# A change to a kernel

A Trainium2 kernel in Tile. Each change is traced through the code before it is run; then its result is given, and at the end why.

## The inputs

From the reference program:

~~~python
D_MODEL = 1024
BATCH = 1
SEQ = 128
DEPTH = 2
DEC_BATCH = 1
DEC_SEQ = 512
PAST_LEN = 128
GRID_W = 64
MIX_W = D_MODEL // 2
N_BRANCH = 3
A_HEADS = 4
A_HEAD_DIM = MIX_W // (2 * A_HEADS)
ROPE_THETA = 10000.0
Q_BLOCK = 128
B_HEADS = 4
B_VDIM = MIX_W // B_HEADS
B_KDIM = B_VDIM // 2
GLA_RANK = 16
GLA_TAU = 16.0
GLA_CHUNK = 32
S5_W = MIX_W
S5_GROUP = 16
S5_G = S5_W // S5_GROUP
S5_P = 64
FFN_DIM = -(-8 * D_MODEL // (3 * 256)) * 256
EPS = 1e-6
IN_WIDTHS = (MIX_W, MIX_W, MIX_W, B_HEADS * B_KDIM, B_HEADS * B_KDIM, MIX_W, MIX_W, 2 * GLA_RANK, S5_W, N_BRANCH * D_MODEL)
IN_DIM = sum(IN_WIDTHS)
kernel_name = "hybrid_diffattn_gla_s5_dit_step"
~~~

The reference program's inputs, by name, type and shape:

~~~text
x_prompt: float32 [1, 128, 1024]
x_sample: float32 [1, 512, 1024]
cache_diff_k: float32 [1, 2, 128, 4, 2, 64]
cache_diff_v: float32 [1, 2, 128, 4, 128]
state_gla: float32 [1, 2, 2, 4, 64, 128]
state_s5: float32 [1, 2, 2, 2, 32, 64]
c: float32 [1, 1024]
c_ctx: float32 [1024]
w_mod: float32 [2, 1024, 6144]
b_mod: float32 [2, 6144]
norm1_g: float32 [2, 1024]
norm2_g: float32 [2, 1024]
w_in: float32 [2, 1024, 6688]
diff_qn_g: float32 [2, 64]
diff_kn_g: float32 [2, 64]
diff_lam: float32 [2, 4, 64]
diff_subln_g: float32 [2, 128]
gla_wa2: float32 [2, 2, 16, 256]
gla_ba: float32 [2, 2, 256]
gla_on_g: float32 [2, 128]
s5_lam_re: float32 [2, 2, 32, 64]
s5_lam_im: float32 [2, 2, 32, 64]
s5_log_dt: float32 [2, 2, 32]
s5_b_re: float32 [2, 2, 32, 64, 16]
s5_b_im: float32 [2, 2, 32, 64, 16]
s5_c_re: float32 [2, 2, 32, 16, 64]
s5_c_im: float32 [2, 2, 32, 16, 64]
s5_d: float32 [2, 512]
s5_w_glu: float32 [2, 512, 1024]
s5_b_glu: float32 [2, 1024]
w_branch: float32 [2, 3, 512, 1024]
w_out: float32 [2, 1024, 1024]
w_ffn_gate: float32 [2, 1024, 2816]
w_ffn_up: float32 [2, 1024, 2816]
w_ffn_down: float32 [2, 2816, 1024]
~~~

## The kernel

This version passes the check below. Parts that the changes do not touch are left out, as marked.

~~~python
import math
from contextlib import ExitStack
import numpy as np
import concourse.bass as bass
import concourse.tile as tile
from concourse import mybir
from concourse._compat import with_exitstack
F32 = mybir.dt.float32
F32R = mybir.dt.float32r
U8 = mybir.dt.uint8
I32 = mybir.dt.int32
AF = mybir.ActivationFunctionType
ALU = mybir.AluOpType
AX = mybir.AxisListType
PSUM = bass.MemoryType.PSUM
DRAM = bass.MemoryType.DRAM
P = 128
L = 2
D = 1024
NP = 128
NS = 512
T = NP + NS
HT = T // 2
# ... lines 24 to 27 left out
SP_ = 82
RV = 1024 + 8 * SP_
RW = RV + 1280
# ... lines 31 to 37 left out
def tile_hybrid(ctx: ExitStack, tc: tile.TileContext, i: dict, o: dict):
    nc = tc.nc
    act, dve, pool, pe, sync = nc.scalar, nc.vector, nc.gpsimd, nc.tensor, nc.sync
    cp = ctx.enter_context(tc.tile_pool(name="cp", bufs=1))
    big = ctx.enter_context(tc.tile_pool(name="big", bufs=1))
    wp = ctx.enter_context(tc.tile_pool(name="wp", bufs=2))
    psd = ctx.enter_context(tc.tile_pool(name="psd", bufs=2, space=PSUM))
    psm = ctx.enter_context(tc.tile_pool(name="psm", bufs=2, space=PSUM))
    dr = ctx.enter_context(tc.tile_pool(name="dr", bufs=1, space=DRAM))
    pss = ctx.enter_context(tc.tile_pool(name="pss", bufs=1, space=PSUM))
    def ps_m(name):
        return psm.tile([P, 2, 512], F32, tag="m", name=name)
    def ps_t(name):
        return pss.tile([P, 2, 512], F32, tag="t", name=name)
    def flat(ps):
        return ps.rearrange("p a b -> p (a b)")
    def hs(hf):
        return slice(hf * HT, (hf + 1) * HT)
    def load(pool_, ap, name, dt=F32, tag=None, bufs=None):
# ... lines 57 to 64 left out
    x = big.tile([P, DC, T], F32, tag="xm", name="x0")
    sync.dma_start(x, i["xT"])
    vec = load(cp, i["vec"], "vec")
    ident = load(cp, i["ident"], "ident")
# ... lines 69 to 73 left out
    rope = cp.tile([P, 2, NS], F32, name="rope")
    def V(l, name, j=0, n=1):
        b = VEC[name][0] + j
        return vec[:, l, b:b + n]
# ... lines 78 to 95 left out
                    wt = (mp or wp).tile([P, 4, 256], F32, tag="raw", name=f"wm{l}_{r}_{kc}", bufs=8 if mp else 3)
# ... lines 97 to 126 left out
    def wload(ap, n, pool_=None):
        k = cnt[0]
        cnt[0] += 1
        raw = wp.tile([P, 1024], F32, tag="raw", name=f"raw{k}", bufs=3)
        sync.dma_start(raw[:, :n], ap)
        hi = (pool_ or wp).tile([P, 1024], F32R, tag="whi", name=f"whi{k}")
# ... lines 133 to 135 left out
    def dense_half(w, off, kcs, xh, xl, hf):
# ... lines 137 to 139 left out
        ps = psd.tile([P, 512], F32, tag="d", name=f"pd{k}")
        last = len(kcs) - 1
        for n, kc in enumerate(kcs):
            wh = hi[:, off + n * P:off + (n + 1) * P]
            wl = lo[:, off + n * P:off + (n + 1) * P]
            for j, (ww, xx) in enumerate(((wh, xh), (wh, xl), (wl, xh))):
                pe.matmul(ps[:, :HT], ww, xx[hf][:, kc, :], start=(n == 0 and j == 0), stop=(n == last and j == 2))
        return ps[:, :HT]
# ... lines 148 to 153 left out
        dense_mm(wload(ap, 1024), 0, list(range(8)), xh, xl, fn)
    def dense_group(pool_, items, xh, xl, pre, mid):
        ws = [wload(ap, 1024, pool_ if n < len(items) - 2 else None) for n, (ap, fn) in enumerate(items)]
        pre()
        for hf in range(2):
            for w, (ap, fn) in zip(ws, items):
                fn(hf, dense_half(w, 0, list(range(8)), xh, xl, hf))
            if hf == 0:
                mid()
# ... lines 163 to 169 stand in the diff
        k = n * nm
        v, y, t1 = (sm[0:w, j, 0:k] for j in range(3))
        dve.tensor_scalar_add(v, pc[0:w, 0:k], EPS)
        dve.tensor_scalar(y.bitcast(I32), v.bitcast(I32), -0.5, RSEED, op0=ALU.mult, op1=ALU.add)
        for _ in range(3):
# ... lines 175 to 180 stand in the diff
            else:
                for m in range(2):
                    pe.matmul(out[m * 64:m * 64 + 64, t * w:(t + 1) * w],
                              y[:, t * 2 + m:t * 2 + m + 1].to_broadcast([w, 64]), ident[0:w, 0:w],
                              start=True, stop=True, tile_position=(0, m * 64))
    def pair(name):
        return [[big.tile([P, DC, HT], F32R, tag=f"h{w}{hf}", name=f"h{w}{hf}{name}") for hf in range(2)] for w in "hl"]
    class Norm:
        def __init__(self, x, a, sh, name):
            self.x, self.a, self.sh, self.name = x, a, sh, name
            self.st = ExitStack()
            self.tp = self.st.enter_context(tc.tile_pool(name=f"n{name}", bufs=1, reuse_waits="tile", side="right"))
# ... lines 193 to 195 left out
        def stats(self, hf):
            x, tp, name = self.x, self.tp, self.name
            acc = tp.tile([P, HT], F32, tag="nacc", name=f"nacc{name}{hf}", bufs=2)
            for c in range(DC):
                if c == 0:
                    act.square(acc, x[:, c, hs(hf)])
                else:
                    sq = tp.tile([P, HT], F32, tag="nt", name=f"nsq{name}{c}{hf}", bufs=self.nb)
# ... lines 204 to 208 left out
        def apply(self, hf):
            a, sh, tp, name = self.a, self.sh, self.tp, self.name
            hh, hl = self.h[0][hf], self.h[1][hf]
# ... lines 212 to 234 left out
    def s5_tables(l, tb, tabs):
        R_d = dr.tile([8, P, RW], F32, name=f"R_d{l}")
        Z_d = dr.tile([32, 32, 240], F32, name=f"Z_d{l}")
# ... lines 238 to 243 left out
        def sm(name, n=32):
            return tb.tile([P, n], F32, tag="s_" + name, name=f"{name}_{l}", bufs=1)
# ... lines 246 to 286 left out
        for _ in range(3):
# ... lines 288 to 295 left out
        def double(X, k, n=None):
# ... lines 297 to 299 left out
        def powers(name, n, r, i_):
            X = tb.tile([P, 2, 32, n], F32, tag=name, name=f"{name}_{l}", bufs=1)
            pool.memset(X[:, 0, :, 0:1], 1.0)
            pool.memset(X[:, 1, :, 0:1], 0.0)
            dve.tensor_copy(X[:, 0, :, 1], r)
            dve.tensor_copy(X[:, 1, :, 1], i_)
            double(X, 1)
            double(X, 2)
            double(X, 4, min(4, n - 5))
            return X
# ... lines 310 to 312 left out
        E64 = tb.tile([P, 2, 32], F32, tag="E64", name=f"E64_{l}", bufs=1)
        cmul(E64[:, 0], E64[:, 1], E8[:, 0, :, 7], E8[:, 1, :, 7], E8[:, 0, :, 1], E8[:, 1, :, 1], tt[:, :, 0], dve, dve)
        PP = tb.tile([P, 2, 32, 10], F32, tag="PP", name=f"PP_{l}", bufs=1)
        pool.memset(PP, 0.0)
        PW = tb.tile([P, 2, 32, 8], F32, tag="PW", name=f"PW_{l}", bufs=1)
        for ri in range(2):
            act.copy(PP[0:64, ri, :, 0:9], PA[0:64, ri])
            act.copy(PP[64:P, ri, :, 1:10], PA[64:P, ri, :, ::-1])
            act.copy(PW[0:64, ri], PA[0:64, ri, :, 7::-1])
            act.copy(PW[64:P, ri], PA[64:P, ri, :, 0:8])
        yield
        for e in range(8):
            gs = slice(e * 4, e * 4 + 4)
            R = tb.tile([P, RW], F32, tag="R", name=f"R{l}_{e}", bufs=2)
            Wt = R[:, 0:1024]
            PH = R[:, 1024:RV].rearrange("p (a b c) -> p a b c", a=2, b=4)
            Vc = R[:, RV:].rearrange("p (g r x o) -> p g r x o", g=4, r=2, o=16)
            tp_ = tb.tile([P, 4, 8, 8], F32, tag="Z", name=f"tp{l}_{e}", bufs=1)
            for rows, w0, w1 in ((slice(0, 64), 17, 0), (slice(64, P), 0, 65)):
                def o64(j):
                    return PH[rows, j, :, w0:w0 + 64].rearrange("p g (a b) -> p g a b", a=8)
                def e1(j):
                    return E1[rows, j, gs, 0:8].unsqueeze(2).to_broadcast([64, 4, 8, 8])
                def e8(j):
                    return E8[rows, j, gs].unsqueeze(3).to_broadcast([64, 4, 8, 8])
                cmul(o64(0), o64(1), e8(0), e8(1), e1(0), e1(1), tp_[rows], dve, dve)
                for j in range(2):
                    act.copy(PH[rows, j, :, w0 + 64:w0 + 65], E64[rows, j, gs].unsqueeze(2))
                    act.copy(PH[rows, j, :, w1:w1 + 17], PH[rows, j, :, w0:w0 + 17])
            bcr = bc8[:, e]
            FBt = tb.tile([P, 2, 4, 32], F32, tag="FB", name=f"FB{l}_{e}", bufs=2)
            pool.memset(FBt[:, :, :, 16:32], 0.0)
            FB = FBt[:, :, :, 0:16]
            tm = tb.tile([P, 4, 10, 16], F32, tag="tm", name=f"tm{l}_{e}", bufs=2)
            tf = tm[:, :, 0, :]
            def fb(j):
                return f[:, j * 32 + e * 4:j * 32 + e * 4 + 4].unsqueeze(2).to_broadcast([P, 4, 16])
            cmul(FB[:, 0], FB[:, 1], bcr[:, 0], bcr[:, 1], fb(0), fb(1), tf, dve, dve)
            Wc = tb.tile([P, 4, 2, 8, 16], F32, tag="Wc", name=f"Wc{l}_{e}", bufs=2)
            def pw(t, n):
                return t.unsqueeze(3).to_broadcast([P, 4, n, 16])
            def mid(t, n):
                return t.unsqueeze(2).to_broadcast([P, 4, n, 16])
            cmul(Wc[:, :, 0], Wc[:, :, 1], pw(PW[:, 0, gs], 8), pw(PW[:, 1, gs], 8),
                 mid(FB[:, 0], 8), mid(FB[:, 1], 8), tm[:, :, 0:8], pool, pool)
            cr, ci = mid(bcr[:, 2], 10), mid(bcr[:, 3], 10)
            tv = tb.tile([P, 4, 10, 16], F32, tag="tm", name=f"tv{l}_{e}", bufs=2)
            dve.tensor_mul(Vc[:, :, 0], cr, pw(PP[:, 0, gs], 10))
            dve.tensor_mul(tv, ci, pw(PP[:, 1, gs], 10))
            dve.tensor_sub(Vc[:, :, 0], Vc[:, :, 0], tv)
            dve.tensor_mul(Vc[:, :, 1], cr, pw(PP[:, 1, gs], 10))
            dve.tensor_mul(tv, ci, pw(PP[:, 0, gs], 10))
            v1 = Vc[:, :, 1].rearrange("p g x o -> p g (x o)")
            dve.scalar_tensor_tensor(v1, v1, -1.0, tv.rearrange("p g x o -> p g (x o)"), op0=ALU.mult, op1=ALU.subtract)
            pt = ps_m(f"pwt{l}_{e}")
            for g in range(4):
                for ri in range(2):
                    pe.transpose(pt[:, g // 2, ((g % 2) * 2 + ri) * P:((g % 2) * 2 + ri + 1) * P],
                                 Wc[:, g, ri].rearrange("p s i -> p (s i)"), ident)
            act.copy(Wt, pt.rearrange("p a b -> p (a b)"))
            pool.dma_start(R_d[e], R)
            pk = ps_m(f"pk{l}_{e}")
            for ri in range(2):
                for g in range(4):
                    for d, rows, at in ((0, slice(0, 64), 0), (1, slice(64, P), 2)):
                        pe.matmul(pk[32 * g:32 * g + 32, d, 0:P], FBt[rows, ri, g, :],
                                  Vc[rows, g, ri, at:at + 8, :].rearrange("p x o -> p (x o)"),
                                  start=(ri == 0), stop=(ri == 1), tile_position=(64 * d, 32 * g))
            Z = tb.tile([P, 240], F32, tag="Z", name=f"Z{l}_{e}", bufs=1)
            act.copy(Z[:, 0:128], pk[:, 1, 0:128])
            act.copy(Z[:, 128:240], pk[:, 0, 16:128])
            dve.tensor_add(Z[:, 112:128], Z[:, 112:128], pk[:, 0, 0:16])
            pool.dma_start(Z_d[gs].rearrange("g i c -> (g i) c"), Z)
            yield
        for s in range(8):
            pool.dma_start(M_d[s * 16:(s + 1) * 16], Z_d[:, 0:16, (7 - s) * 16:(7 - s) * 16 + P].rearrange("g i c -> i g c"))
    def gla_chunk(l, c, hh, hl, gp, ld, r_sb, wa2, ob, kab, st=None):
        def tD(role, shape, bufs=1):
            return gp.tile(shape, F32, tag="g_" + role, name=f"{role}_{l}_{c}", bufs=bufs)
        def tU(role, name, bufs=2):
            return gp.tile([P, T], F32, tag="g_" + role, name=f"{name}_{l}_{c}", bufs=bufs)
        bcrc = tD("bcrc", [P, 2, T])
        qk = tD("qk", [P, 2, T])
        vf0 = tU("u", "vf0", 3)
        items = [(ld(2 + c), lambda hf, ps: act.copy(qk[:, 0, hs(hf)], ps)),
                 (ld(c), lambda hf, ps: act.mul(qk[:, 1, hs(hf)], ps, 0.125)),
                 (ld(4 + 2 * c), lambda hf, ps: act.copy(vf0[:, hs(hf)], ps))]
        if st:
            st(items)
        for d in range(2):
            j = d * 2 + c
            ps = ps_m(f"pla{l}_{j}")
            for hf in range(2):
                pe.matmul(ps[:, hf, :HT], wa2[32 * j:32 * j + 32, :], r_sb[32 * j:32 * j + 32, hf * HT:(hf + 1) * HT],
                          start=True, stop=True, tile_position=(32 * j, 0))
            ps = ps[:, :, :HT]
# ... lines 409 to 414 left out
            for t in range(5):
                ts_ = slice(t * P, (t + 1) * P)
                if d == 0:
                    dve.tensor_tensor_scan(bcrc[:, 0, ts_], ones, mn[:, ts_], 0.0, ALU.mult, ALU.add)
                else:
                    dve.tensor_tensor_scan(bcrc[:, 1, ts_][:, ::-1], ones, mn[:, ts_][:, ::-1], 0.0, ALU.mult, ALU.add)
        if not st:
            for ap, fn in items:
                dense(ap, hh, hl, fn)
        vt = tD("vt", [P, 5, 256])
        for hd in range(2):
            vf = tU("u", "vf1", 3) if hd else vf0
            if hd:
                dense(ld(5 + 2 * c), hh, hl, lambda hf, ps: act.copy(vf[:, hs(hf)], ps))
            pt = flat(ps_t(f"pvt{l}_{c}_{hd}"))
            for t in range(5):
                pe.transpose(pt[:, t * P:(t + 1) * P], vf[:, t * P:(t + 1) * P], ident)
# ... lines 432 to 438 stand in the diff
            act.activation(dec[:, d, :].unsqueeze(2), ends[d], AF.Exp, scale=1.0 / 16)
        act.activation(XD, XD, AF.Exp, scale=1.0 / 16)
        pool.tensor_mul(XD, XD, qk[:, 0:1, :].to_broadcast([P, 2, T]))
        kdT = tD("ka", [P, 2, 5, P], kab)
        for d in range(2):
            pt = flat(ps_t(f"pkd{l}_{c}_{d}"))
            for t in range(5):
                pe.transpose(pt[:, t * P:(t + 1) * P], XD[:, d, t * P:(t + 1) * P], ident)
            act.copy(kdT[:, d], pt[:, :T].rearrange("p (t e) -> p t e", t=5))
        S = tD("S", [P, 2, 5, P])
        sync.dma_start(S[:, 0, 1, :], i["sgla"][l, :, 0, c, :])
        sync.dma_start(S[:, 1, 4, :], i["sgla"][l, :, 1, c, :])
        for stp in range(4):
            pS = ps_t(f"pS{l}_{c}_{stp}")
            for d in range(2):
                t = (0, 1, 2, 3)[stp] if d == 0 else (0, 4, 3, 2)[stp]
                for hd in range(2):
                    pe.matmul(pS[hd * 64:hd * 64 + 64, d, 0:P], kdT[:, d, t, hd * 64:hd * 64 + 64],
                              vt[:, t, hd * P:(hd + 1) * P], start=True, stop=True, tile_position=(0, hd * 64))
                if stp == 0:
                    act.copy(S[:, d, 0, :], pS[:, d, 0:P])
                    sync.dma_start(o["gla"][l, d, :, c, :], S[:, d, 0, :])
                else:
                    nx = t + 1 if d == 0 else t - 1
                    dve.scalar_tensor_tensor(S[:, d, nx, :], S[:, d, t, :], dec[:, d, t:t + 1], pS[:, d, 0:P],
                                             op0=ALU.mult, op1=ALU.add)
        at = tD("ka", [P, 5, 2, P], kab)
        for lev in range(8):
            if l == 0:
                step("m0b")
# ... lines 469 to 475 stand in the diff
                rb = rv[:, :, 1, 0:1].to_broadcast([P, nb, h])
                dve.tensor_sub(kx[:, :, 0], rf, bv[:, :, 0])
                dve.tensor_sub(qx[:, :, 1], bv[:, :, 1], rf)
                dve.tensor_sub(qx[:, :, 0], rv[:, :, 0], rb)
                dve.tensor_sub(kx[:, :, 1], rb, rv[:, :, 1])
                act.activation(X, X, AF.Exp, scale=1.0 / 16)
                pool.tensor_mul(X[:, 0], X[:, 0], qk[:, 0])
                dve.tensor_mul(X[:, 1], X[:, 1], qk[:, 1])
                km, qm = X[:, 0], X[:, 1]
            else:
                q2 = tU("u", "q2", 3)
                act.mul(q2, qk[:, 1], 2.0)
# ... lines 488 to 495 stand in the diff
                dst = at[:, tg[0]:tg[-1] + 1].rearrange("p t r k -> p r t k")
                if lev == 0:
                    act.copy(dst, src)
# ... lines 499 to 505 stand in the diff
            rows = slice(hd * 64, hd * 64 + 64)
            bgs = tU("bg", f"bg{hd}", 1)
            def bgf(hf, ps):
                act.activation(bgs[:, hs(hf)], ps, AF.Tanh, scale=0.5)
                dve.scalar_tensor_tensor(bgs[:, hs(hf)], bgs[:, hs(hf)], 1.0, ps, op0=ALU.add, op1=ALU.mult)
            dense(ld(8 + 2 * c + hd), hh, hl, bgf)
            po = ps_m(f"po{l}_{c}_{hd}")
            for t in (1, 2, 3, 4, 0):
                dst = po[:, 0, (t - 1) * P:t * P] if t else po[:, 1, 0:P]
                ts_ = slice(t * P, (t + 1) * P)
                pe.matmul(dst, vt[:, t, hd * P:(hd + 1) * P], at[:, t, hd, :], start=True, stop=(t == 0))
                if t:
                    for d in range(2):
                        pe.matmul(dst, S[rows, d, t, :], qE[rows, d, ts_], start=False, stop=(d == 1))
            sq = tU("u", f"sq{hd}", 3)
            act.square(sq[:, 0:NP], po[:, 1, 0:P])
            act.square(sq[:, NP:T], po[:, 0, :])
            pn = flat(ps_t(f"pn{l}_{c}_{hd}"))
            rstd(sq, P, 5, 1, 3, f"g{l}_{c}_{hd}", pn)
            rs = tU("u", f"rs{hd}", 3)
            dve.tensor_mul(rs, bgs, pn[:, :T])
            on = V(l, "on")
            k = 2 * c + hd
            obf = ob[:, k, :]
            dve.scalar_tensor_tensor(obf[:, 0:NP], po[:, 1, 0:P], on, rs[:, 0:NP], op0=ALU.mult, op1=ALU.mult)
            dve.scalar_tensor_tensor(obf[:, NP:T], po[:, 0, :], on, rs[:, NP:T], op0=ALU.mult, op1=ALU.mult)
    def att_raw(l, h, w, hh, hl, araw, ld):
# ... lines 533 to 566 stand in the diff
        segs = [(kn, 0, NP, 0, 0)] if qt == 0 else [(ck[:, h], 0, NP, 0, 0), (kn, NP, 192, 0, NP), (kn, HT, HT, 1, 0)]
        E, st = [], ap_.tile([P, 8], F32, tag="st", name=f"st{l}_{h}_{qt}", bufs=3)
        for m in range(2):
            rows = slice(m * 64, m * 64 + 64)
            pS = ps_m(f"ps{l}_{h}_{qt}_{m}")
            for src, a, n, bank, off in segs:
                pe.matmul(pS[:, bank, off:off + n], qn[rows, q0:q0 + P], src[rows, a:a + n], start=True, stop=True)
            e = ap_.tile([P, T], F32, tag="a_E", name=f"E{qt}{m}_{l}_{h}", bufs=4)
            if qt == 0:
                sv, ev = pS[:, 0, 0:NP], e[:, 0:NP]
            else:
                sv, ev = pS[:, :, :HT], h2(e)
            dve.reduce_max(st[:, m:m + 1], sv, axis=AX.X if qt == 0 else AX.XY)
            dve.tensor_scalar_mul(st[:, m:m + 1], st[:, m:m + 1], -0.125)
            act.activation(ev, sv, AF.Exp, scale=0.125, bias=st[:, m:m + 1], accum_out=st[:, 2 + m:3 + m])
            E.append(e)
        return E, st
    def att_b(l, h, qt, ap_, qkv, cv, lamt, oT, ES):
        qn, kn, vt = qkv
        E, st = ES
        q0 = qt * P
        nk = NP if qt == 0 else T
        dve.reciprocal(st[:, 4:6], st[:, 2:4])
        dve.tensor_mul(st[:, 6:7], st[:, 5:6], lamt)
        dve.tensor_scalar_mul(E[1][:, :nk], E[1][:, :nk], st[:, 6:7])
        dve.scalar_tensor_tensor(E[0][:, :nk], E[0][:, :nk], st[:, 4:5], E[1][:, :nk], op0=ALU.mult, op1=ALU.add)
        pw = flat(ps_t(f"pw{l}_{h}_{qt}"))
        for t in range(nk // P):
            pe.transpose(pw[:, t * P:(t + 1) * P], E[0][:, t * P:(t + 1) * P], ident)
        WT = ap_.tile([P, T], F32, tag="a_WT", name=f"WT{qt}_{l}_{h}", bufs=1)
        act.copy(WT[:, :nk], pw[:, :nk])
        po = pw[:, 640:768]
        for t in range(nk // P):
# ... lines 600 to 607 stand in the diff
        dve.scalar_tensor_tensor(oT, oT, subg_of[l], pn[:, :T], op0=ALU.mult, op1=ALU.mult)
    subg_of = {}
    def s5_alloc(l, e, sp):
        Vt = sp.tile([P, 8, P], F32, tag="s_V", name=f"V{l}_{e}", bufs=2)
        M = sp.tile([P, 4, P], F32, tag="s_M", name=f"M{l}_{e}", bufs=2)
        PH = sp.tile([P, 2, 4, SP_], F32, tag="s_PH", name=f"PH{l}_{e}", bufs=2)
        W = sp.tile([P, 4, 2, P], F32, tag="s_W", name=f"W{l}_{e}", bufs=2)
        return W, PH, M, Vt
    def s5_load(e, tiles, tabs):
        W, PH, M, Vt = tiles
        sync.dma_start(W.rearrange("p a b c -> p (a b c)"), tabs[0][e, :, 0:1024])
        sync.dma_start(PH.rearrange("p a b c -> p (a b c)"), tabs[0][e, :, 1024:RV])
    def s5_load2(e, tiles, tabs):
        W, PH, M, Vt = tiles
        sync.dma_start(M, tabs[1][:, e * 4:e * 4 + 4, :])
        sync.dma_start(Vt, tabs[0][e, :, RV:].rearrange("p (g x) -> p g x", g=8)[:, :, 16:144])
    def s5_pre(l, e, sp, r8, tiles, ut, s0, fs):
        gs = slice(e * 4, e * 4 + 4)
        u = ut[e // 4][:, (e % 4) * 4:(e % 4) * 4 + 4, :]
        W, PH, M, Vt = tiles
        def tU(role, name, bufs=2):
            return sp.tile([P, 2, 4, SP_], F32, tag="s_" + role, name=f"{name}{l}_{e}", bufs=bufs)
        DEC = sp.tile([P, 4, SP_], F32, tag="s_DEC", name=f"DEC{l}_{e}", bufs=2)
        pool.tensor_mul(DEC, dmask.unsqueeze(1).to_broadcast([P, 4, SP_]),
                        r8[:, e * 4:e * 4 + 4].unsqueeze(2).to_broadcast([P, 4, SP_]))
        pd = ps_m(f"pds{l}_{e}")
        for g in range(4):
            for ri in range(2):
                pe.matmul(pd[:, ri, g * 81:(g + 1) * 81], W[:, g, ri, :], u[:, g, :], start=True, stop=True)
        pdv = pd[:, :, 0:324].rearrange("p r (g n) -> p r g n", g=4)
        dS = tU("dS", "dS")
        act.copy(dS[0:64, :, :, 1:17], pdv[0:64, :, :, 0:16])
# ... lines 640 to 662 stand in the diff
            op(H[hi, ri, :, 80::-1], P1[hi, ri, :, 0:81], P2[hi, 1 - ri, :, 0:81])
            op(fs[hi, ri, gs].unsqueeze(2), P1[hi, ri, :, 81:82], P2[hi, 1 - ri, :, 81:82])
        pool.tensor_copy(fs[lo, :, gs].unsqueeze(3), H[lo, :, :, 16:17])
        return u, H, M, Vt
    def s5_post(l, e, ctx_, ysb, y_d):
        u, H, M, Vt = ctx_
        py = flat(ps_t(f"py{l}_{e}"))
        for g in range(4):
            dst = py[:, g * 81:(g + 1) * 81]
            pe.matmul(dst, M[:, g, :], u[:, g, :], start=True, stop=False)
            for ri in range(2):
                mm = pe.matmul(dst, Vt[:, 2 * g + ri, :], H[:, ri, g, 0:81], start=False, stop=(ri == 1))
# ... lines 675 to 681 stand in the diff
        wsel = i["w_in"]
        def ld(j):
            return wsel[l, j]
        hh, hl = nm.h
        x = nm.x
        xsrc = i["xT"] if l == 0 else dr.tile([P, DC, T], F32, name=f"xs{l}")
        if l:
            pool.dma_start(xsrc, x)
        u_d = dr.tile([8, 512, 81], F32, name=f"u_d{l}")
        y_d = dr.tile([32, 16, 8, 81], F32, name=f"y_d{l}")
        lam_init = 0.8 - 0.6 * math.exp(-0.3 * l)
        with ExitStack() as st:
            lp = st.enter_context(tc.tile_pool(name=f"lp{l}", bufs=1, reuse_waits="tile"))
            lt = lp.tile([P, 8], F32, tag="lt", name=f"lt{l}")
            hv = lp.tile([P, 8], F32, tag="hv", name=f"hv{l}")
            dve.tensor_scalar_mul(hv, V(l, "bglu", 0, 8), 0.5)
            dve.tensor_scalar_mul(V(l, "on"), V(l, "on"), 0.5)
            dve.tensor_scalar_mul(lt[:, 5:6], V(l, "sub"), 1.0 - lam_init)
            subg_of[l] = lt[:, 5:6]
            mg = big.tile([P, DC, T], F32, tag="xm", name=f"mg{l}")
            ob = lp.tile([P, 4, 648], F32, tag="of", name=f"ob{l}")[:, :, 0:T]
# ... lines 703 to 714 left out
            def branch(r, ohl_, ds, first):
                for dp in ds:
                    w = wload(i["w_branch"][l, r, dp], 1024)
                    for s in range(2):
                        d = dp * 2 + s
                        if first:
                            dense_mm(w, s * 512, list(range(4)), *map(halves, ohl_), lambda hf, ps: dve.scalar_tensor_tensor(
                                mg[:, d, hs(hf)], mg[:, d, hs(hf)], 1.0, ps, op0=ALU.add, op1=ALU.mult))
                        else:
                            g = lp.tile([P, 8 * 81], F32, tag="G", name=f"G{l}_{r}_{d}", bufs=2)
                            gate(r, d, g)
                            def fin(hf, ps):
                                dve.scalar_tensor_tensor(g[:, hs(hf)], g[:, hs(hf)], 1.0, ps, op0=ALU.add, op1=ALU.mult)
                                pool.tensor_add(mg[:, d, hs(hf)], mg[:, d, hs(hf)], g[:, hs(hf)])
                            dense_mm(w, s * 512, list(range(4)), *map(halves, ohl_), fin)
            def ohl(pool_, name, tag="o"):
                return (pool_.tile([P, 4, T], F32R, tag=tag + "h", name=f"{tag}h{name}{l}"),
                        pool_.tile([P, 4, T], F32R, tag=tag + "l", name=f"{tag}l{name}{l}"))
# ... lines 733 to 735 left out
            def early():
# ... lines 737 to 740 left out
                if l == 0:
                    with tc.tile_pool(name=f"cw{l}", bufs=1, reuse_waits="tile") as cw:
# ... lines 743 to 755 left out
            def gla(gp, kab):
# ... lines 757 to 759 left out
                if l == 0:
                    dense(r_it[0], hh, hl, r_it[1])
                    gla_chunk(l, 0, hh, hl, gp, ld, r_sb, wa2, ob, kab)
                else:
                    with tc.tile_pool(name=f"gw{l}", bufs=2, reuse_waits="tile") as gw:
                        gla_chunk(l, 0, hh, hl, gp, ld, r_sb, wa2, ob, kab,
                                  lambda items: dense_group(gw, [r_it] + items, hh, hl, lambda: nm.stats(1), lambda: nm.apply(1)))
                if l > 0:
                    early()
                gla_chunk(l, 1, hh, hl, gp, ld, r_sb, wa2, ob, kab)
# ... lines 770 to 772 left out
                close_tabs()
            arp = st.enter_context(tc.tile_pool(name=f"ar{l}", bufs=1, reuse_waits="tile"))
            with tc.tile_pool(name=f"gp{l}", bufs=1, reuse_waits="tile") as gp:
                gla(gp, 2)
            if l == 0:
                drain("m0b")
            def araw(name):
                return arp.tile([P, T], F32, tag="araw", name=name, bufs=3)
# ... lines 781 to 790 stand in the diff
                ysb = lp.tile([P, 4, 648], F32, tag="of", name=f"ysb{l}").rearrange("p a (b n) -> p (a b) n", n=81)
                sync.dma_start(s0, i["ss5"][l])
                for q in range(2):
                    for s in range(8):
# ... lines 795 to 818 stand in the diff
                och = ohl(yp, "c", "oc")
                ydv = y_d.rearrange("g o t n -> (g o) t n")
                def y_chunk(c):
                    yc = yp.tile([P, 8, 81], F32, tag="yc", name=f"yc{l}_{c}", bufs=1)
                    tt = yp.tile([P, 8, 81], F32, tag="yt", name=f"yt{l}_{c}", bufs=2)
                    sync.dma_start(tt, u_d[:, c * P:(c + 1) * P, :].rearrange("s p n -> p s n"))
                    sync.dma_start(yc, ydv[c * P:(c + 1) * P])
                    ycf = yc.rearrange("p s n -> p (s n)")
                    t = tt.rearrange("p s n -> p (s n)")
                    dve.scalar_tensor_tensor(ycf, t, V(l, "s5d", c), ycf, op0=ALU.mult, op1=ALU.add)
                    act.square(t, ycf)
                    dve.tensor_scalar(t, t, 0.044715, 1.0, op0=ALU.mult, op1=ALU.add)
                    dve.tensor_mul(t, t, ycf)
                    act.activation(t, t, AF.Tanh, scale=0.7978845608028654)
                    dve.scalar_tensor_tensor(ycf, t, 1.0, ycf, op0=ALU.add, op1=ALU.mult)
                    hi_v = yh[0][:, c, :].rearrange("p (n s) -> p s n", s=8)
                    lo_v = yh[1][:, c, :].rearrange("p (n s) -> p s n", s=8)
                    for a, b, n in ((0, 0, 16), (16, 17, 64)):
                        act.copy(hi_v[:, :, a:a + n], yc[:, :, b:b + n])
                        dve.tensor_sub(lo_v[:, :, a:a + n], yc[:, :, b:b + n], hi_v[:, :, a:a + n].bitcast(F32))
                def glu_block(c):
                    w = wload(i["w_glu"][l, c], 1024)
                    t = yp.tile([P, 648], F32, tag="yt", name=f"gt{l}_{c}", bufs=2)
                    dense_mm(w, 512, list(range(4)), *map(halves, yh), lambda hf, ps: act.activation(
                        t[:, hs(hf)], ps, AF.Tanh, scale=0.25, bias=hv[:, 4 + c:5 + c]))
                    av = yp.tile([P, 648], F32, tag="yc", name=f"ga{l}_{c}", bufs=1)
                    def glu(hf, ps):
                        dve.tensor_scalar(av[:, hs(hf)], ps, 0.25, hv[:, c:c + 1], op0=ALU.mult, op1=ALU.add)
                        dve.scalar_tensor_tensor(av[:, hs(hf)], t[:, hs(hf)], 1.0, av[:, hs(hf)], op0=ALU.add, op1=ALU.mult)
                    dense_mm(w, 0, list(range(4)), *map(halves, yh), glu)
                    split(och[0][:, c, :], och[1][:, c, :], av[:, 0:T])
                oa = lp.tile([P, 4, 648], F32, tag="of", name=f"oa{l}")[:, :, 0:T]
                with tc.tile_pool(name=f"ap{l}", bufs=1, reuse_waits="tile") as ap_:
                    ck = load(ap_, i["ck"][l], f"ck{l}", tag="ck")
                    cv = load(ap_, i["cv"][l], f"cv{l}", tag="cv")
                    lv = ap_.tile([P, 2, 2, 64], F32, tag="lv", name=f"lv{l}")
                    sync.dma_start(lv.rearrange("p a b k -> p (a b) k"), i["lamv"][:, l])
                    dve.tensor_mul(lv[:, :, 0], lv[:, :, 0], lv[:, :, 1])
                    dve.reduce_sum(lt[:, 0:2], lv[:, :, 0], axis=AX.X)
                    act.activation(lt[:, 2:4], lt[:, 0:2], AF.Exp)
# ... lines 859 to 865 stand in the diff
                        if n + 1 < 20:
                            h1, q1 = units[n + 1]
# ... lines 868 to 876 stand in the diff
                        if h == 1 and qt < 2:
                            for c in ((0, 1), (2, 3))[qt]:
                                glu_block(c)
                        if n in (9, 12, 15, 18):
                            branch(2, och, ((9, 12, 15, 18).index(n),), False)
                oah = ohl(lp2, "a")
                split4(oah, oa)
                branch(0, oah, range(4), False)
# ... lines 885 to 888 left out
        x2 = big.tile([P, DC, T], F32, tag="xm", name=f"x2_{l}")
# ... lines 890 to 893 left out
        with tc.tile_pool(name=f"wo{l}", bufs=4, reuse_waits="tile") as wo:
# ... lines 895 to 897 left out
            for hf in range(2):
                for c in range(4, 8):
                    resid(x, c, hf, dense_half(ws[c - 4], 0, k8, mgh, mgl, hf), mod["g1"])
                if hf == 0:
                    nm = Norm(x, mod["a2"], mod["sh2"], f"b{l}")
                    nm.stats(0)
                    nm.apply(0)
        hh, hl = nm.h
        with tc.tile_pool(name=f"fp{l}", bufs=1, reuse_waits="tile") as fp:
            groups = [[0, 1]] + [list(range(2 + g * 4, 6 + g * 4)) for g in range(5)]
            for gi, grp in enumerate(groups):
# ... lines 909 to 925 left out
                if not gi:
                    with tc.tile_pool(name=f"fw{l}", bufs=2, reuse_waits="tile") as fw:
# ... lines 928 to 936 left out
                else:
                    ffn_fill(6)
                    with tc.tile_pool(name=f"wd{l}", bufs=4, reuse_waits="tile") as wd:
# ... lines 940 to 948 left out
        for _ in range(n):
            next(gens[name], None)
    def drain(name):
        for _ in gens[name]:
            pass
    def open_tabs(l):
        tb = tb_st.enter_context(tc.tile_pool(name=f"tb{l}", bufs=1, reuse_waits="tile", side="right"))
# ... lines 956 to 960 left out
    with tc.tile_pool(name="m0", bufs=1, reuse_waits="tile") as mp:
# ... lines 962 to 971 left out
        mraw = mp.tile([P, 1024], F32, tag="raw", name="mraw", bufs=8)
# ... lines 973 to 994 left out
    def first(l, x):
        mod = mod_of(l)
        nm = Norm(x, mod["a1"], mod["sh1"], f"a{l}")
# ... lines 998 to 1004 left out
    nm = run_layer(0, nm0, mod_of(0), tabs, fill0, ffn_fill, lambda x: first(1, x))
    y_out(run_layer(1, nm, mod_of(1), tabs, lambda: None, lambda gi: None, lambda x: y_out(x, 0)), 1)
def _blk(w):
    K, M = w.shape[-2:]
# ... lines 1009 to 1028 left out
    put("qn", np.tile(a["diff_qn_g"], (1, 2)).T[:, :, None])
    put("kn", np.tile(a["diff_kn_g"], (1, 2)).T[:, :, None])
# ... lines 1031 to 1104 left out
def _post(r):
    f = np.ascontiguousarray
    y = r["y"].transpose(2, 1, 0).reshape(T, D)
    dk = r["dk"].reshape(L, 4, 2, 64, NP).transpose(0, 4, 1, 2, 3)[None]
# ... lines 1109 to 1124 left out
~~~

## The check

Each version is built for the chip and then run in the instruction-level simulator with its race detector on. The run must end, and the outputs must be finite and agree with the reference within bounds. A version can fail by a data race, a semaphore race, a deadlock, NaN or inf, wrong values, a read of memory that it has not written, or a refusal by the build. The simulator fills memory that was never written with NaN and refuses most reads of bytes that still belong to an earlier tile. Tile gives a tile its slot at its first write; tiles of one tag take their slots in the order in which the code first writes them, while other ready work may be reordered; a deadlock over slots is found when the kernel is built. The race detector takes semaphore waits and drains, with what follows from them, as order. Queue order serves between TensorE's matmuls and transposes, except in the row-tile case below; on another engine it does not order a compute instruction's write after an earlier compute instruction's read, whatever the distance. It also counts as data races, when nothing orders them, two engines on one PSUM bank and 32-partition quadrant, reads included; two matmuls from different row tiles of one tiling mode into one bank and quadrant; and two Pool instructions in which different Q7 cores both read or both write the same 16 partitions, the cores being counted from each operand's start partition. A wait on an engine's compute instruction covers its earlier compute instructions. Most reads of SBUF or PSUM bytes last written under another tensor's name are refused, padding included.

## Change 1, to the kernel above

~~~diff
--- before.py
+++ after.py
@@ -163,7 +163,9 @@
     def h2(ap):
         return ap.rearrange("p (a b) -> p a b", a=2)
     def rstd(sq, w, n, nm, col, name, pt):
-        out, pc = pt[:, 0:n * w], pt[:, 1000:1010]
+        rstd_b(rstd_a(sq, w, n, nm, col, name, pt), w, n, nm, pt)
+    def rstd_a(sq, w, n, nm, col, name, pt):
+        pc = pt[:, 1000:1010]
         for t in range(n):
             pe.matmul(pc[0:w, t * nm:(t + 1) * nm], sq[:, t * w:(t + 1) * w], avg[:, col:col + nm], start=True, stop=True)
         sm = cp.tile([P, 3, 10], F32, tag="rsm", name="rsm" + name, bufs=2)
@@ -175,6 +177,9 @@
             dve.tensor_mul(t1, v, y)
             dve.scalar_tensor_tensor(t1, t1, -0.5, y, op0=ALU.mult, op1=ALU.mult)
             dve.scalar_tensor_tensor(y, t1, 1.5, y, op0=ALU.add, op1=ALU.mult)
+        return y
+    def rstd_b(y, w, n, nm, pt):
+        out = pt[:, 0:n * w]
         for t in range(n):
             if nm == 1:
                 pe.transpose(out[:, t * w:(t + 1) * w], y[:, t:t + 1].to_broadcast([w, P]), ident[0:w, 0:w])
@@ -432,7 +437,7 @@
             act.copy(vt[:, :, hd * P:(hd + 1) * P], pt[:, :T].rearrange("p (t e) -> p t e", t=5))
         b5 = bcrc.rearrange("p d (t k) -> p d t k", t=5)
         ends = (b5[:, 0, :, 127:128], b5[:, 1, :, 0:1])
-        XD = tD("X", [P, 2, T], 2)
+        XD = tD("X", [P, 2, T], 3)
         dec = gp.tile([P, 2, 5], F32, tag="dec", name=f"dec{l}_{c}", bufs=2)
         for d in range(2):
             dve.tensor_sub(XD[:, d].rearrange("p (t k) -> p t k", t=5), ends[d].to_broadcast([P, 5, P]), b5[:, d])
@@ -469,7 +474,7 @@
             if lev < 7:
                 h = LEVELS[lev]
                 nb = T // (2 * h)
-                X = tD("X", [P, 2, T], 2)
+                X = tD("X", [P, 2, T], 3)
                 bv, rv, kx, qx = (ap.rearrange("p (n w h) -> p n w h", w=2, h=h) for ap in
                                   (bcrc[:, 0], bcrc[:, 1], X[:, 0], X[:, 1]))
                 rf = bv[:, :, 0, h - 1:h].to_broadcast([P, nb, h])
@@ -488,8 +493,8 @@
                 km, qm = qk[:, 0], q2
             for tg in ((0, 1, 2), (3, 4)):
                 pa = ps_m(f"pa{l}_{c}_{lev}_{tg[0]}")
-                for r in range(2):
-                    for n, t in enumerate(tg):
+                for n, t in enumerate(tg):
+                    for r in range(2):
                         pe.matmul(pa[:, r, n * P:(n + 1) * P], km[r * 64:r * 64 + 64, t * P:(t + 1) * P],
                                   qm[r * 64:r * 64 + 64, t * P:(t + 1) * P], start=True, stop=True)
                 src = pa[:, :, 0:len(tg) * P].rearrange("p r (t k) -> p r t k", k=P)
@@ -499,7 +504,7 @@
                 else:
                     for r in range(2):
                         dve.copy_predicated(dst[:, r], masks[:, lev:lev + 1, :].to_broadcast([P, len(tg), P]), src[:, r])
-        qE = tD("qE", [P, 2, T])
+        qE = tD("X", [P, 2, T], 3)
         act.activation(qE, bcrc, AF.Exp, scale=1.0 / 16)
         pool.tensor_mul(qE, qE, qk[:, 1:2, :].to_broadcast([P, 2, T]))
         for hd in range(2):
@@ -533,34 +538,37 @@
         raw = araw(f"araw{l}_{h}_{w}")
         dense(ld(12 + w * 4 + h), hh, hl, lambda hf, ps: act.copy(raw[:, hs(hf)], ps))
         return raw
-    def att_pre(l, h, hh, hl, ap_, araw, ld, raws=None):
-        def tU(role, name, bufs=1):
-            return ap_.tile([P, T], F32, tag="a_" + role, name=f"{name}_{l}_{h}", bufs=bufs)
-        qkt = []
-        for w, gn in ((0, "qn"), (1, "kn")):
-            raw = raws[w] if raws else att_raw(l, h, w, hh, hl, araw, ld)
-            sq = tU("sq", f"sq{w}")
-            act.square(sq, raw)
-            pn = flat(ps_t(f"pqn{l}_{h}_{w}"))
-            rstd(sq, P, 5, 2, 0, f"q{l}_{h}_{w}", pn)
-            qn = tU("qn" if w == 0 else "kn", f"qn{w}", 2)
-            dve.scalar_tensor_tensor(qn, raw, V(l, gn), pn[:, :T], op0=ALU.mult, op1=ALU.mult)
-            if w == 1:
-                sync.dma_start(o["dk"][l, h], qn[:, 0:NP])
-            sw = tU("sq", f"sw{w}")
-            dve.stream_shuffle(sw[:, 0:NS], qn[:, NP:T], [j ^ 16 for j in range(32)])
-            dve.tensor_mul(sw[:, 0:NS], sw[:, 0:NS], rope[:, 1, :])
-            dve.tensor_mul(qn[:, NP:T], qn[:, NP:T], rope[:, 0, :])
-            dve.tensor_add(qn[:, NP:T], qn[:, NP:T], sw[:, 0:NS])
-            qkt.append(qn)
-        vraw = raws[2] if raws else att_raw(l, h, 2, hh, hl, araw, ld)
+    def att_qk(*args):
+        g = att_qk2(*args)
+        next(g)
+        return next(g)
+    def att_qk2(l, h, w, raw, pool_, sqp):
+        def tS(name):
+            return sqp.tile([P, T], F32, tag="a_sq", name=f"{name}{w}_{l}_{h}", bufs=1)
+        sq = tS("sq")
+        act.square(sq, raw)
+        pn = flat(ps_t(f"pqn{l}_{h}_{w}"))
+        y = rstd_a(sq, P, 5, 2, 0, f"q{l}_{h}_{w}", pn)
+        yield
+        rstd_b(y, P, 5, 2, pn)
+        qn = pool_.tile([P, T], F32, tag="a_kn" if w else "a_qn", name=f"qn{w}_{l}_{h}", bufs=1)
+        dve.scalar_tensor_tensor(qn, raw, V(l, "kn" if w else "qn"), pn[:, :T], op0=ALU.mult, op1=ALU.mult)
+        if w == 1:
+            sync.dma_start(o["dk"][l, h], qn[:, 0:NP])
+        sw = tS("sw")
+        dve.stream_shuffle(sw[:, 0:NS], qn[:, NP:T], [j ^ 16 for j in range(32)])
+        dve.tensor_mul(sw[:, 0:NS], sw[:, 0:NS], rope[:, 1, :])
+        pool.tensor_mul(qn[:, NP:T], qn[:, NP:T], rope[:, 0, :])
+        pool.tensor_add(qn[:, NP:T], qn[:, NP:T], sw[:, 0:NS])
+        yield qn
+    def att_v(l, h, vraw, pool_):
         sync.dma_start(o["dv"][l, h], vraw[:, 0:NP])
         pt = flat(ps_t(f"pavt{l}_{h}"))
         for t in range(5):
             pe.transpose(pt[:, t * P:(t + 1) * P], vraw[:, t * P:(t + 1) * P], ident)
-        vt = tU("vt", "vt", 2)
+        vt = pool_.tile([P, T], F32, tag="a_vt", name=f"vt_{l}_{h}", bufs=1)
         act.copy(vt, pt[:, :T])
-        return qkt[0], qkt[1], vt
+        return vt
     def att_a(l, h, qt, ap_, qkv, ck):
         qn, kn, vt = qkv
         q0 = qt * P
@@ -600,8 +608,8 @@
             vv = vt[:, t * P:(t + 1) * P] if (qt == 0 or t > 0) else cv[:, h * P:(h + 1) * P]
             pe.matmul(po, vv, WT[:, t * P:(t + 1) * P], start=(t == 0), stop=(t == nk // P - 1))
         act.copy(oT[:, q0:q0 + P], po)
-    def att_post(l, h, ap_, oT):
-        sq = ap_.tile([P, T], F32, tag="a_sq", name=f"sqo_{l}_{h}", bufs=1)
+    def att_post(l, h, sqp, oT):
+        sq = sqp.tile([P, T], F32, tag="a_sq", name=f"sqo_{l}_{h}", bufs=1)
         act.square(sq, oT)
         pn = flat(ps_t(f"pon{l}_{h}"))
         rstd(sq, P, 5, 1, 3, f"o{l}_{h}", pn)
@@ -640,23 +648,22 @@
         act.copy(dS[0:64, :, :, 18:82], pdv[0:64, :, :, 17:81])
         act.copy(dS[64:P, :, :, 81:65:-1], pdv[64:P, :, :, 0:16])
         act.copy(dS[64:P, :, :, 64:0:-1], pdv[64:P, :, :, 17:81])
-        dve.memset(dS[0:64, :, :, 0:1], 0.0)
-        dve.memset(dS[64:P, :, :, 65:66], 0.0)
-        dve.tensor_copy(dS[0:64, :, :, 17:18], s0[0:64, :, gs].unsqueeze(3))
-        dve.tensor_copy(dS[64:P, :, :, 0:1], s0[64:P, :, gs].unsqueeze(3))
-        P1, P2, H = tU("P1", "P1"), tU("P2", "P2"), tU("H", "H")
-        def rot():
-            fv = "p r g n -> p r (g n)"
-            for j, Pj in ((0, P1), (1, P2)):
-                dve.tensor_mul(Pj.rearrange(fv), dS.rearrange(fv),
-                               PH[:, j:j + 1].rearrange(fv).to_broadcast([P, 2, 4 * SP_]))
-        rot()
+        pool.memset(dS[0:64, :, :, 0:1], 0.0)
+        pool.memset(dS[64:P, :, :, 65:66], 0.0)
+        pool.tensor_copy(dS[0:64, :, :, 17:18], s0[0:64, :, gs].unsqueeze(3))
+        pool.tensor_copy(dS[64:P, :, :, 0:1], s0[64:P, :, gs].unsqueeze(3))
+        P1, P2, H = tU("P1", "P1", 1), tU("P2", "P2", 1), tU("H", "H")
+        for ri in range(2):
+            dve.tensor_mul(P1[:, ri], dS[:, ri], PH[:, 0])
+            dve.tensor_mul(P2[:, ri], dS[:, ri], PH[:, 1])
         dve.tensor_add(P1[:, 0], P1[:, 0], P2[:, 1])
         dve.tensor_sub(P1[:, 1], P1[:, 1], P2[:, 0])
         fl = "p g n -> p (g n)"
         for ri in range(2):
             dve.tensor_tensor_scan(dS[:, ri].rearrange(fl), DEC.rearrange(fl), P1[:, ri].rearrange(fl), 0.0, ALU.mult, ALU.add)
-        rot()
+        for ri in range(2):
+            dve.tensor_mul(P1[:, ri], dS[:, ri], PH[:, 0])
+            dve.tensor_mul(P2[:, ri], dS[:, ri], PH[:, 1])
         lo, hi = slice(0, 64), slice(64, P)
         for ri, op in ((0, dve.tensor_sub), (1, dve.tensor_add)):
             op(H[lo, ri], P1[lo, ri], P2[lo, 1 - ri])
@@ -675,7 +682,7 @@
         act.copy(ysb[:, e * 4:e * 4 + 4, :].rearrange("p g n -> p (g n)"), py[:, 0:324])
         if e % 4 == 3:
             for t in range(8):
-                pool.dma_start(y_d[(e // 4) * 16:(e // 4) * 16 + 16, :, t, :].rearrange("g o n -> o g n"),
+                sync.dma_start(y_d[(e // 4) * 16:(e // 4) * 16 + 16, :, t, :].rearrange("g o n -> o g n"),
                                ysb[t * 16:(t + 1) * 16, (e // 4) * 16:(e // 4) * 16 + 16, :])
         return mm
     def run_layer(l, nm, mod, tabs, fill, ffn_fill, after):
@@ -781,10 +788,11 @@
             lp2 = st.enter_context(tc.tile_pool(name=f"lp2_{l}", bufs=1, reuse_waits="tile"))
             obh = ohl(lp2, "b")
             split4(obh, ob)
+            qkp = st.enter_context(tc.tile_pool(name=f"qk{l}", bufs=1, reuse_waits="tile"))
+            qkv = {0: [], 1: []}
             with tc.tile_pool(name=f"spa{l}", bufs=1, reuse_waits="tile", side="right") as spa, \
                     tc.tile_pool(name=f"spb{l}", bufs=1, reuse_waits="tile", side="right") as sp:
-                ts = {0: s5_alloc(l, 0, spa)}
-                ts[1] = s5_alloc(l, 1, spa)
+                ts = {e: s5_alloc(l, e, spa) for e in range(2)}
                 s0 = spa.tile([P, 2, 32], F32, tag="s0", name=f"s0_{l}")
                 fs = spa.tile([P, 2, 32], F32, tag="fs", name=f"fs{l}")
                 ut = [spa.tile([P, 16, 81], F32, tag="s_u", name=f"u{l}_{q}", bufs=2) for q in range(2)]
@@ -795,24 +803,37 @@
                         sync.dma_start(ut[q][s * 16:(s + 1) * 16],
                                        u_d[s, q * 256:(q + 1) * 256, :].rearrange("(g i) n -> i g n", i=16))
                     s5_load(q, ts[q], tabs[l])
+                raws = {}
+                def raw_fill(h, w):
+                    raws[h, w] = att_raw(l, h, w, hh, hl, araw, ld)
+                raw_fill(0, 0)
                 r8 = tabs[l][2]
                 s5_load2(0, ts[0], tabs[l])
                 prev = s5_pre(l, 0, sp, r8, ts[0], ut, s0, fs)
                 s5_load2(1, ts[1], tabs[l])
-                raw0 = []
                 for e in range(8):
                     nxt = s5_pre(l, e + 1, sp, r8, ts[e + 1], ut, s0, fs) if e < 7 else None
-                    mm = s5_post(l, e, prev, ysb, y_d)
                     if e < 6:
                         ts[e + 2] = s5_alloc(l, e + 2, spa)
                         s5_load(e + 2, ts[e + 2], tabs[l])
+                    mm = s5_post(l, e, prev, ysb, y_d)
+                    if e < 6:
                         s5_load2(e + 2, ts[e + 2], tabs[l])
                     prev = nxt
                     with tc.issue_after(mm.ins):
-                        if e in (0, 2, 4):
-                            raw0.append(att_raw(l, 0, e // 2, hh, hl, araw, ld))
-                        elif e < 7:
-                            branch(1, obh, ((1, 3, 5, 6).index(e),), True)
+                        if e in (0, 1):
+                            raw_fill(0, e + 1)
+                        elif e < 6:
+                            branch(1, obh, (e - 2,), True)
+                        else:
+                            raw_fill(1, e - 6)
+                        if e in (1, 3):
+                            qk = att_qk2(l, 0, e // 2, raws[0, e // 2], qkp, qkp)
+                            next(qk)
+                        elif e in (2, 4):
+                            qkv[0].append(next(qk))
+                        elif e == 5:
+                            qkv[0].append(att_v(l, 0, raws[0, 2], qkp))
                 sync.dma_start(o["s5"][l], fs)
             with tc.tile_pool(name=f"yp{l}", bufs=1, reuse_waits="tile") as yp:
                 yh = ohl(lp2, "y")
@@ -859,7 +880,6 @@
                     dve.tensor_sub(lt[:, 4:5], lt[:, 3:4], lt[:, 2:3])
                     dve.tensor_scalar_add(lt[:, 4:5], lt[:, 4:5], -lam_init)
                     lam = lt[:, 4:5]
-                    qkv = {0: att_pre(l, 0, hh, hl, ap_, araw, ld, raw0)}
                     units = [(h, qt) for h in range(4) for qt in range(5)]
                     es = {units[0]: att_a(l, 0, 0, ap_, qkv[0], ck)}
                     for n, (h, qt) in enumerate(units):
@@ -868,9 +888,12 @@
                             es[(h1, q1)] = att_a(l, h1, q1, ap_, qkv[h1], ck)
                         att_b(l, h, qt, ap_, qkv[h], cv, lam, oa[:, h, :], es.pop((h, qt)))
                         if qt == 1 and h < 3:
-                            qkv[h + 1] = att_pre(l, h + 1, hh, hl, ap_, araw, ld)
+                            p1 = ap_ if h % 2 == 0 else qkp
+                            qkv[h + 1] = [att_qk(l, h + 1, w, raws[1, w] if h == 0 else att_raw(l, h + 1, w, hh, hl, araw, ld), p1, qkp)
+                                          for w in range(2)]
+                            qkv[h + 1].append(att_v(l, h + 1, att_raw(l, h + 1, 2, hh, hl, araw, ld), p1))
                         if qt == 4:
-                            att_post(l, h, ap_, oa[:, h, :])
+                            att_post(l, h, qkp, oa[:, h, :])
                         if h == 0 and qt >= 3:
                             for c in ((0, 1), (2, 3))[qt - 3]:
                                 y_chunk(c)
~~~

### Trace

1. Hunks in diff order.
 - `rstd` is split into `rstd_a` (matmuls into `pc = pt[:, 1000:1010]`, then the DVE iteration, returning `y`) and `rstd_b` (transposes or matmuls into `pt[:, 0:n*w]`).
 - GLA: the three `tD("X", ...)` calls now have 3 slots; `qE` moves from tag `g_qE` to tag `g_X`.
 - GLA: the `r` and `n, t` loops around the `pa` matmuls are swapped.
 - `att_pre` becomes `att_qk`, a generator `att_qk2` with a yield between `rstd_a` and `rstd_b`, and `att_v`. Tags `a_sq`, `a_qn`, `a_kn`, `a_vt` have one slot per pool. Two rope operations go to Pool.
 - `att_post` takes its `a_sq` from another pool.
 - `s5_pre`: four small operations go to Pool, `P1` and `P2` drop to one slot, and the broadcast `rot` becomes separate multiplies.
 - The `y_d` store goes from `pool` to `sync`.
 - `run_layer`: new pool `qkp`, `raw_fill`, `s5_alloc` and `s5_load` ahead of `s5_post`, and a new schedule inside `tc.issue_after(mm.ins)`, with `next(qk)` at e = 1, 2, 3, 4.
 - Attention: the first `att_pre` call goes; later heads alternate `ap_` and `qkp`.

2. The split of `rstd`, called back to back. `rstd` passes the same `pt` to both halves. `y` is a slice of `sm`, tag `rsm` with 2 slots, and nothing allocates between the halves. Old operations and old order: this closes for the unsplit callers. A caller that separates the halves keeps both `y` and `pt` alive over the gap, which step 6 takes up.

3. GLA tags. Per chunk, `g_X` is first written by `XD`, by seven level tiles (lev 0 to 6), then by `qE`: nine tiles in three slots. Does `qE` block a later one? `XD` is last read by the `pkd` transposes and each level tile by its `pa` matmuls, all before `qE`. `qE` is last read by the `po` matmuls of hd = 1; in the next chunk `XD` and the first level tile can take the other two slots, and `qE` does not wait on the next chunk. Space is 2 + 1 slots of [P,2,T] before and 3 after, equal. This closes.

4. The swapped loops. For tg = (0,1,2) the order becomes (t0,r0), (t0,r1), (t1,r0), and so on. Row tile 0 writes `pa[:, 0, ...]`, row tile 64 writes `pa[:, 1, ...]`. One [2,512] fp32 half is 2048 bytes, one bank, so the row tiles never meet in a bank. Every matmul has `start=True, stop=True` and its own columns; the Trainium skill's PSUM page says a first matmul clears bits and leaves other data, so earlier columns survive. This closes.

5. PSUM slots. `psd` has 2 x 1 bank, `psm` 2 x 2 banks, and `pss` is `bufs=1` with `ps_t` giving a [P,2,512] tile under tag `t`: 2 + 4 + 2 = 8 banks, all there are. So every `ps_t` tile shares one slot, and one must be done with before the next is first written.

6. The split generator in the S5 loop. Which `ps_t` tiles lie between its halves?
 - e = 0: `s5_post(l, 0)` writes `py{l}_0` and copies it to `ysb`; then `raw_fill(0, 1)` runs, which uses only `psd`.
 - e = 1: `s5_post(l, 1)` writes and drains `py{l}_1`. Then `raw_fill(0, 2)`, `qk = att_qk2(l, 0, 0, raws[0, 0], qkp, qkp)` and `next(qk)`. This runs `pn = flat(ps_t(...))` and `rstd_a`, whose `pe.matmul(pc[0:w, ...])` is the first write of `pn`. `pn` takes the single slot. The generator stops at `yield`.
 - e = 2: `s5_pre(l, 3)` uses `ps_m`. `s5_post(l, 2)` runs `py = flat(ps_t(f"py{l}_{e}"))` and `pe.matmul(dst, M[:, g, :], u[:, g, :], start=True, stop=False)`: a first write of tag `t`, which needs `pn`'s slot.
 - Only afterwards, inside `with tc.issue_after(mm.ins)`, come `branch(1, obh, (0,), True)` and `qkv[0].append(next(qk))`, which runs `rstd_b(y, P, 5, 2, pn)` and the `scalar_tensor_tensor` that reads `pn[:, :T]`.

7. Can the scheduler bring the second half forward past `py{l}_2`? A tile's release depends on all its accessors, so `pn` is not released before the `rstd_b` writes and the read into `qn`. With `nm = 2`, `rstd_b` takes the `else` branch, `pe.matmul(out[m * 64:m * 64 + 64, ...])`: TensorE instructions. They are traced inside `issue_after(mm.ins)`, and `mm` is the last `pe.matmul(dst, Vt[...], ...)` of `s5_post(l, 2)`, on the same engine, so each gets an edge to `mm`. `mm` writes `py{l}_2`. The cycle is: `py{l}_2` waits for the release of `pn`; that release waits for `rstd_b`'s matmuls; they wait for `mm`; `mm` needs `py{l}_2`'s slot. No reordering breaks it, since each link is a slot or an explicit edge.

8. Might `pn` be freed after `rstd_a`, since the DVE has already copied its statistics into `sm`? No: `rstd_b` gets the same `pn` through `out = pt[:, 0:n * w]` and writes it, and the later multiply reads it. The accesses belong to one tile. The same shape recurs at e = 3 and e = 4 with `py{l}_4`, and in layer 1.

9. `att_qk` as used for heads 1 to 3 calls `next(g)` twice with nothing between, so its `pn` is finished before another `ps_t`. That use closes.

10. `araw` has 3 slots. Raws (0,0), (0,1), (0,2) fill them by e = 1; raw (1,0) at e = 6 needs (0,0), last read by the head's first `act.square` and `scalar_tensor_tensor`; (1,1) at e = 7 needs (0,1). Both are used earlier in the code, so this adds no second cycle.

11. Alternate pools. Head 1 goes to `ap_`, head 2 to `qkp` at h = 1, qt = 1, after `att_b(0, 4)` last read head 0's tiles; head 3 goes to `ap_` after head 1. This closes.

12. `s5_pre` and loads. `P1` and `P2` with one slot are last read by the `op` lines of the same call. Moving `s5_load(e + 2)` ahead writes only `W` and `PH`, whose slot mates were used in `s5_pre(l, e)`; `M` and `Vt` are loaded after `s5_post`. Per half, `rot` wrote P1 = dS x PH[0] and P2 = dS x PH[1], as the new loop does. The moved Pool operands (`dS`, `s0`, `qn`, `rope`, `sw`) are in SBUF, so PSUM is not touched. The `sync` store has the same source and destination.

13. Space. `qkp` adds four [P,T] fp32 slots, 4 x 2560 = 10240 bytes, to the S5 phase; `P1` and `P2` give back 2 x 2624 = 5248 bytes. Lines of the live pools are left out, so the total cannot be formed.

14. Ranking. The slot cycle of steps 6 and 7 is certain on every schedule and is met while the kernel is built, before any data can be wrong. A space refusal is only possible. The forecast is a deadlock over the single `t` slot between `pn` and `py{l}_2`.

Verdict before the run: it deadlocks (chance of passing: 3 in 100).

### Result

The version deadlocked.

~~~text
DeadlockException: Deadlock detected!
Tile x2_0_8216 (needed by I-8217, InstDMACopy from kernel.py::914) is waiting for a slot of tag 'xm' of pool 'big' (bufs=1); all of that tag's slots are held by mg0_495.
Tile M0_4_4189 (needed by I-4208, InstDMACopy from kernel.py::630) is waiting for a slot of tag 's_M' of pool 'spa0' (bufs=2); all of that tag's slots are held by M0_2_3923, M0_3_4046.
Tile V0_4_4188 (needed by I-4209, InstDMACopy from kernel.py::631) is waiting for a slot of tag 's_V' of pool 'spa0' (bufs=2); all of that tag's slots are held by V0_2_3922, V0_3_4045.
Tile whi94_4509 (needed by I-4511, InstTensorCopy from kernel.py::124) is waiting for a slot of tag 'whi' of pool 'wp' (bufs=2); all of that tag's slots are held by whi84_4212, whi89_4363.
Tile py0_2_4194 (needed by I-4195, InstMatmult from kernel.py::679) is waiting for a slot of tag 't' of pool 'pss' (bufs=1); all of that tag's slots are held by pqn0_0_0_4128.
Tile raw107_4860 (needed by I-4861, InstDMACopy from kernel.py::131) is waiting for a slot of tag 'raw' of pool 'wp' (bufs=3); all of that tag's slots are held by raw104_4779, raw94_4507, raw99_4651.
Tile DEC0_7_4722 (needed by I-4723, InstTensorTensor from kernel.py::639) is waiting for a slot of tag 's_DEC' of pool 'spb0' (bufs=2); all of that tag's slots are held by DEC0_5_4443, DEC0_6_4587.
Tile H0_4_4311 (needed by I-4327, InstTensorTensor from kernel.py::669) is waiting for a slot of tag 's_H' of pool 'spb0' (bufs=2); all of that tag's slots are held by H0_2_4025, H0_3_4168.
Tile P10_5_4463 (needed by I-4466, InstTensorTensor from kernel.py::657) is waiting for a slot of tag 's_P1' of pool 'spb0' (bufs=1); all of that tag's slots are held by P10_4_4309.
Tile P20_5_4464 (needed by I-4467, InstTensorTensor from kernel.py::658) is waiting for a slot of tag 's_P2' of pool 'spb0' (bufs=1); all of that tag's slots are held by P20_4_4310.
[cut]
~~~

## Trying a fix

Steps 6 and 7 found this. `py0_2_4194`, needed by the matmul I-4195, waits for tag `t` of pool `pss` (bufs=1), held by `pqn0_0_0_4128`, the `pn` that `next(qk)` leaves open. The other printed waits likely follow from it; the message is cut.

~~~diff
--- before.py
+++ after.py
@@ -817,4 +817,6 @@
                         ts[e + 2] = s5_alloc(l, e + 2, spa)
                         s5_load(e + 2, ts[e + 2], tabs[l])
+                    if e in (2, 4):
+                        qkv[0].append(next(qk))
                     mm = s5_post(l, e, prev, ysb, y_d)
                     if e < 6:
@@ -831,6 +833,4 @@
                             qk = att_qk2(l, 0, e // 2, raws[0, e // 2], qkp, qkp)
                             next(qk)
-                        elif e in (2, 4):
-                            qkv[0].append(next(qk))
                         elif e == 5:
                             qkv[0].append(att_v(l, 0, raws[0, 2], qkp))
~~~

At e = 2 and 4 the second half now stands before `s5_post` and outside its `issue_after`, so `pn` is released without needing `mm`. Only `s5_pre`, which uses `ps_m`, lies between the halves. The deadlock could have hidden a fault: a Pool core race, since `s5_pre` writes `dS[64:P]` with cores counted from partition 64 beside the full-height `DEC` multiply. This risk weighs heavily. Chance of passing: 42 in 100.

The patched version passed the check.

The run confirms that resuming `qk` before `s5_post` builds and passes; it was not run on a chip. This cures the fault and gives up `s5_post` and the `branch` call between the halves. The forecast's "Only `s5_pre`" is inexact: `s5_alloc` and `s5_load` also lie there, neither writing PSUM. Its heavily weighed Pool core race did not show. The patch moves the resume ahead of `s5_post` and takes it out of `issue_after` in one step, so the run does not tell whether dropping the edge alone would have been enough.

## Why change 1 failed

A tile of a one-slot tag is released only after its last access, and the next tile of the tag waits for that before its first write. The rule is in the code (`bufs=1` for `pss`, and the edge that `tc.issue_after(mm.ins)` adds). The instructions of the second half that still access the held tile must therefore not depend on an instruction that uses a later tile of the tag. Before the change, `rstd` ran whole, with no `ps_t` tile first written between its halves.

On a chip. The build stops while the instructions are being ordered, so no program exists and nothing reaches a chip.

The trace in hindsight. The forecast of a deadlock was right, by the real cause. Steps 6 and 7 decided it and hold. The recounts hold: 2 + 4 + 2 = 8 banks, 10240 and 5248 bytes, nine `g_X` tiles. Step 13 left the space total open because lines are left out; the patched version passed, so it fits. The recurrence that step 8 names, with its first half at e = 3 and its second at e = 4, was not run by itself; the patch moves the resume at e = 4 as well.

To carry over. When a routine is split by a `yield` around a tile of a one-slot tag, list every tile of that tag first written in the gap, and check whether the second half waits, through data, a slot or an explicit edge such as that of `issue_after`, for an instruction that uses such a tile.
